# A change to a kernel

A Trainium2 kernel in Tile. Each change is traced through the code before it is run; then its result is given, and at the end why.

## The inputs

From the reference program:

~~~python
D_MODEL = 1024
BATCH = 1
SEQ = 256
DEPTH = 1
PLE_DIM = 256
EPS = 1e-6
SSD_HEADS = 16
SSD_HEAD_DIM = 64
SSD_INNER = SSD_HEADS * SSD_HEAD_DIM
SSD_GROUPS = 2
SSD_STATE = 64
SSD_CONV = 4
SSD_CHUNK = 128
SSD_CONV_CH = SSD_INNER + 2 * SSD_GROUPS * SSD_STATE
ATT_HEADS = 16
ATT_HEAD_DIM = 64
ATT_INNER = ATT_HEADS * ATT_HEAD_DIM
MOBA_BLOCK = 256
MOBA_TOPK = 3
MOBA_QCHUNK = 16
ROPE_THETA = 10000.0
IN_SPLITS = (SSD_INNER, SSD_CONV_CH, SSD_HEADS, ATT_INNER, ATT_INNER, ATT_INNER, D_MODEL, D_MODEL)
IN_WIDTH = 7440
N_GROUPS = 4
EXPERTS_PER_GROUP = 8
TOPK_IN_GROUP = 2
D_EXPERT = 256
kernel_name = "hybrid_ssd_moba_hiermoe_block"
~~~

The reference program's inputs, by name, type and shape:

~~~text
x: float32 [1, 256, 1024]
p: float32 [1, 1, 256, 256]
positions: int32 [1, 256]
attn_norm_w: float32 [1, 1024]
w_in: float32 [1, 1024, 7440]
conv_w: float32 [1, 4, 1280]
conv_b: float32 [1, 1280]
dt_bias: float32 [1, 16]
a_log: float32 [1, 16]
d_skip: float32 [1, 16]
ssd_norm_w: float32 [1, 1024]
w_ssd_out: float32 [1, 1024, 1024]
w_attn_out: float32 [1, 1024, 1024]
w_out: float32 [1, 1024, 1024]
moe_norm_w: float32 [1, 1024]
w_router_group: float32 [1, 1024, 4]
b_router_group: float32 [1, 4]
w_router_expert: float32 [1, 1024, 32]
b_router_expert: float32 [1, 32]
w_exp_gate: float32 [1, 4, 8, 1024, 256]
w_exp_up: float32 [1, 4, 8, 1024, 256]
w_exp_down: float32 [1, 4, 8, 256, 1024]
ple_norm_w: float32 [1, 1024]
w_ple: float32 [1, 256, 1024]
w_ple_gate: float32 [1, 1024, 1024]
final_norm_w: float32 [1024]
~~~

## The kernel

This version passes the check below. Parts that the changes do not touch are left out, as marked.

~~~python
from collections import deque
import numpy as np
import concourse.bass as bass
import concourse.tile as tile
from concourse import mybir
from concourse.bass import ds
F32 = mybir.dt.float32
F32R = mybir.dt.float32r
BF16 = mybir.dt.bfloat16
I32 = mybir.dt.int32
U32 = mybir.dt.uint32
AF = mybir.ActivationFunctionType
OP = mybir.AluOpType
AX = mybir.AxisListType
ET = mybir.EngineType
PSUM = bass.MemoryType.PSUM
DRAM = bass.MemoryType.DRAM
P = 128
D = 1024
S = 256
NT = S // P
NK = D // P
NE = 32
CAP = 32
PREFETCH = {171: 5, 100: 2, 170: 1, 130: 3, 108: 1, 155: 5}
SPLIT_AHEAD = 2
SPLIT_UNTIL = 56
LOAD_AHEAD = 4
LOAD_UNTIL = 26
NPRE = 22
FIRST = 1
SCORES_FIRST = 200
NT1 = ((6, 0), (7, 0))
OUT_ACT = 384
GU_ORDER = {(7, 1): ((0, 1, 2), (3,))}
EARLY_SPLITS = 5
SPLIT_FIRST = 260
PLE_AT = 72
EMBED_AT = 6
MAXOV = 16
EPS = 1e-6
NPAGE = 24
NQUART = 4
BIG = -1.0e30
MAGIC = 12582912.0
IN_CHUNKS = (
# ... lines 47 to 52 left out
def columns(widths):
    at, o = {}, 0
    for n, w in widths:
        at[n] = (o, w)
        o += w
    return at, o
CST, CSTW = columns((("slot1", 32), ("io32", 32), ("gid", 32), ("io16", 16), ("eid", 1), ("r32", 8)))
PAR, PARW = columns((("mnw", 8), ("pnw", 8), ("br", 36), ("even", 8)))
EARLY, EARLYW = columns((("triu", 128), ("zero", 128), ("cmask", 128), ("ones", 128), ("invf", 32),
                         ("cw", 40), ("cb", 10), ("snw", 8), ("dskip", 8), ("alog", 16), ("dtb", 16)))
CSAW = EARLY["cw"][0]
def two_over_pi_parts():
# ... lines 65 to 69 left out
    for _ in range(6):
# ... lines 71 to 74 left out
        e -= 11
    return parts
def split_row_blocks(w, cols):
    out = []
    for c0, cw in cols:
        for h in range(2):
            out.append(w[h * 512:(h + 1) * 512, c0:c0 + cw].reshape(4, P, cw).transpose(1, 0, 2).reshape(-1))
    return np.concatenate(out)
def rows_apart(w):
    e, r, c = w.shape
    return np.ascontiguousarray(w.reshape(e, r // P, P, c).transpose(0, 2, 1, 3)).reshape(e, r, c)
def feature_cols(v):
    return v.reshape(-1, P).T
def lay_out(a):
    half = [(0, 512), (512, 512)]
    c = np.zeros((P, CSTW), np.float32)
    ca = np.zeros((P, CSAW), np.float32)
    i = np.arange(P)
    def put(n, v):
        m, d = (CST, c) if n in CST else (EARLY, ca)
        d[:, m[n][0]:m[n][0] + m[n][1]] = v
    put("triu", i[:, None] <= i[None, :])
    put("ones", 1.0)
    put("cmask", np.where(i[None, :] <= i[:, None], 0.0, BIG))
    put("invf", 10000.0 ** (-np.arange(32) / 32))
    put("slot1", np.arange(1, 33))
    put("io32", np.arange(32))
    put("gid", np.arange(32) // 8)
    put("io16", np.arange(16))
    put("eid", i[:, None])
    put("r32", CAP * np.arange(1, 9))
    f = lambda n: np.asarray(a[n])[0]
    every = lambda v: np.broadcast_to(v, (P, len(v)))
    par = np.concatenate([
        feature_cols(f("moe_norm_w")),
        feature_cols(f("ple_norm_w")),
        every(np.concatenate([f("b_router_group"), f("b_router_expert")])),
        np.zeros((P, 8), np.float32),
    ], axis=1)
    par1 = np.concatenate([
        np.concatenate([feature_cols(f("conv_w")[t]) for t in range(4)], axis=1),
        feature_cols(f("conv_b")),
        feature_cols(f("ssd_norm_w")),
        feature_cols(np.repeat(f("d_skip"), 64)),
        every(f("a_log")),
        every(f("dt_bias")),
    ], axis=1)
    wr = np.concatenate([f("w_router_group"), f("w_router_expert")], axis=1)
    return {
        "ident": np.eye(P, dtype=np.float32),
        "cst": c,
        "rank_c": np.concatenate([i[:, None] < i[None, :], np.ones((P, P))], axis=1).astype(mybir.dt.np(BF16)),
        "csa": ca,
        "par": np.ascontiguousarray(par),
        "par1": np.ascontiguousarray(par1),
        "x": np.asarray(a["x"])[0],
        "p": np.asarray(a["p"])[0, 0],
        "pos": np.ascontiguousarray(np.asarray(a["positions"])[0].reshape(NT, P).T),
        "anw": f("attn_norm_w")[None],
        "fnw": np.asarray(a["final_norm_w"])[None],
        "wr": np.ascontiguousarray(wr.reshape(NK, P, 36).transpose(1, 0, 2)),
        "w_in": split_row_blocks(f("w_in"), [(c0, cw) for _, c0, cw in IN_CHUNKS]),
        "w_so": split_row_blocks(f("w_ssd_out"), half),
        "w_ao": split_row_blocks(f("w_attn_out"), half),
        "w_o": split_row_blocks(f("w_out"), half),
        "w_pg": split_row_blocks(f("w_ple_gate"), half),
        "w_ple": f("w_ple"),
        "w_g": rows_apart(f("w_exp_gate").reshape(NE, D, 256)),
        "w_u": rows_apart(f("w_exp_up").reshape(NE, D, 256)),
        "w_d": rows_apart(f("w_exp_down").reshape(NE, 256, D)),
    }
def build(tc, nc, A, out):
    from contextlib import ExitStack
    with ExitStack() as ctx:
        ctx.enter_context(tc.manual_schedule(engines={ET.SP}))
        emit(ctx, tc, nc, A, out)
def emit(ctx, tc, nc, A, out):
    V, SC, PE, G, SP = nc.vector, nc.scalar, nc.tensor, nc.gpsimd, nc.sync
    kp = ctx.enter_context(tc.tile_pool(name="keep", bufs=1))
    sm = ctx.enter_context(tc.tile_pool(name="small", bufs=2))
    pgp = ctx.enter_context(tc.tile_pool(name="pages", bufs=NPAGE))
    qp = ctx.enter_context(tc.tile_pool(name="quarter", bufs=NQUART))
    psp = ctx.enter_context(tc.tile_pool(name="psum", bufs=1, space=PSUM))
    drp = ctx.enter_context(tc.tile_pool(name="dram", bufs=1, space=DRAM))
    def pg(shape, name, dt=F32):
        return pgp.tile([P] + shape, dt, tag="pg", name=name)
    def qt(shape, name, dt=F32):
        return qp.tile([P] + shape, dt, tag="qt", name=name)
    def acc(name, n=2):
        return [psp.tile([P, 512], F32, tag="acc", name=f"{name}_{i}", bufs=4) for i in range(n)]
    def ps1(shape, name, parts=P, dt=F32):
        return psp.tile([parts] + shape, dt, tag="s", name=name, bufs=2)
    def ps2(shape, name, parts=P, dt=F32):
        return psp.tile([parts] + shape, dt, tag="pt", name=name, bufs=1)
    def ps3(shape, name, parts=P):
        return psp.tile([parts] + shape, F32, tag="o", name=name, bufs=1)
    mm = lambda o, l, r, start, stop: PE.matmul(o, l, r, start=start, stop=stop, skip_group_check=True)
    def mmh(o, l, r, start, stop):
        with tc.high_priority(offset=FIRST):
            mm(o, l, r, start, stop)
    def late(f):
        return lambda *a, **k: tc.keep_in_program_order(f(*a, **k))
    cst = kp.tile([P, CSTW], F32, name="cst")
    par = kp.tile([P, PARW], F32, name="par")
    C = lambda n: cst[:, CST[n][0]:CST[n][0] + CST[n][1]]
    R = lambda n: par[:, PAR[n][0]:PAR[n][0] + PAR[n][1]]
    x_sb = pg([NT, D], "x_sb")
    early = pg([2048], "early")
    E_ = lambda n: early[:, EARLY[n][0]:EARLY[n][0] + EARLY[n][1]]
    eo = [EARLYW]
    def et(shape, parts=P):
        n = int(np.prod(shape))
        a = early[0:parts, eo[0]:eo[0] + n]
        eo[0] += n
        assert eo[0] <= 2048
        if len(shape) == 1:
            return a
        names = "abcd"[:len(shape)]
        return a.rearrange(f"p ({' '.join(names)}) -> p {' '.join(names)}", **dict(zip(names, shape)))
    xn = pg([NT, D], "xn")
    spread = lambda n: bass.AP(tensor=A[n].tensor, offset=A[n].offset, ap=[[0, P], [1, D]])
    ident = kp.tile([P, P], F32, name="ident")
# ... lines 197 to 215 left out
    def w_load(b):
        n, h, src, off, cw = blocks[b]
        t = pg([4, cw], f"wr{b}")
        raws[b] = t
        tf = t.rearrange("p k c -> p (k c)")
        for o, n in ((0, 2 * cw), (2 * cw, 2 * cw)) if b == 0 else ((0, 4 * cw),):
            SP.dma_start(tf[:, o:o + n], bass.AP(tensor=A[src].tensor, offset=A[src].offset + off + o,
                                                 ap=[[4 * cw, P], [1, n]]))
            if b == 0 and o == 0:
                SP.dma_start(x_sb[:, 1, :], A["x"][P:2 * P, :])
    def split(hi, lo, raw, pieces, scales=None):
        n = raw.shape[1]
        if scales is not None:
            for i in range(n):
                sc = scales[:, i:i + 1]
                SC.activation(hi[:, i], raw[:, i], AF.Copy, scale=sc)
                V.scalar_tensor_tensor(lo[:, i], raw[:, i], sc, hi[:, i].bitcast(F32), op0=OP.mult, op1=OP.subtract)
            return
        st = n // pieces
        for i in range(pieces):
            split_rows(hi, lo, raw, slice(i * st, (i + 1) * st))
    def split_rows(hi, lo, raw, s):
        SC.copy(hi[:, s], raw[:, s])
        V.tensor_tensor(lo[:, s], raw[:, s], hi[:, s].bitcast(F32), op=OP.subtract)
    def w_split(b):
        cw = blocks[b][4]
        his[b], los[b] = pg([4, cw], f"wh{b}", F32R), pg([4, cw], f"wl{b}", F32R)
        with tc.high_priority(offset=SPLIT_FIRST if b > 2 else 1):
            split(his[b], los[b], raws.pop(b), 2)
    w_load(0)
    w_load(1)
    pos_i = kp.tile([P, NT], I32, name="pos_i")
    SP.dma_start(pos_i, A["pos"])
    rank_c = kp.tile([P, 2 * P], BF16, name="rank_c")
# ... lines 250 to 254 left out
    mhalf = kp.tile([P, 4], F32, name="mhalf")
    G.memset(mhalf, -0.5)
    def rms_inv(ss, n, scale, eps, name, E=V):
        v = sm.tile([P, n], F32, name="v" + name, tag="rv")
        r = sm.tile([P, n], F32, name="r" + name, tag="rr")
        E.tensor_scalar(v, ss, scale, eps, op0=OP.mult, op1=OP.add)
        G.tensor_tensor(r, v, mhalf[:, 0:n], op=OP.pow)
        return r
    hT_hi, hT_lo = pg([NK, S], "hT_hi", F32R), pg([NK, S], "hT_lo", F32R)
    inv1 = {}
    def norm_factor(t):
        if t == 0:
            ss = sm.tile([P, 2], F32, name="ss0")
# ... lines 268 to 270 left out
            tot = sm.tile([P, 1], F32, name="tot0")
            V.tensor_tensor(tot, ss[:, 0:1], ss[:, 1:2], op=OP.add)
        else:
# ... lines 274 to 276 left out
            tot = sm.tile([P, 1], F32, name="tot1")
            SC.activation(pg([D], "sq1"), x_sb[:, t, :], AF.Square, accum_out=tot)
        inv1[t] = rms_inv(tot, 1, 1.0 / D, EPS, f"a{t}")
    def norm_scale(t):
        for j in range(2):
            s = slice(512 * j, 512 * j + 512)
            if t:
                SC.activation(xn[:, t, s], xn[:, t, s], AF.Copy, scale=inv1[t])
            else:
                V.scalar_tensor_tensor(xn[:, t, s], x_sb[:, t, s], inv1[t], anb[:, s], op0=OP.mult, op1=OP.mult)
    def norm_transpose(t, j, between=lambda: None):
        ts_ = slice(t * P, (t + 1) * P)
        pt = ps1([4, P], f"hTp{t}{j}")
        for k4 in range(4):
            k = 4 * j + k4
            PE.transpose(pt[:, k4, :], xn[:, t, k * P:(k + 1) * P], ident)
        between()
        ks = slice(4 * j, 4 * j + 4)
        SC.copy(hT_hi[:, ks, ts_], pt)
        V.tensor_tensor(hT_lo[:, ks, ts_], pt, hT_hi[:, ks, ts_].bitcast(F32), op=OP.subtract)
    start = tc.manual_schedule(engines={ET.PE, ET.Activation, ET.DVE})
    start.__enter__()
    def row_splits(b):
        his[b], los[b] = (pg([4, blocks[b][4]], f"w{i}{b}", F32R) for i in "hl")
        rows = iter(range(4))
        def some_rows():
            i = next(rows)
            split_rows(his[b], los[b], raws[b], slice(i, i + 1))
            if i == 3:
                raws.pop(b)
        return some_rows
# ... lines 308 to 316 left out
    CW = lambda tap, f: cwh[:, tap * 10 + f:tap * 10 + f + 1]
    CB = lambda f: cwh[:, 40 + f:41 + f]
    trig = {}
    def emit_trig():
        W = NT * 32
# ... lines 322 to 327 left out
        posf = sm.tile([P, NT], F32, name="posf", tag="posf")
# ... lines 329 to 336 left out
        V.tensor_scalar(rd, pr, MAGIC, MAGIC, op0=OP.add, op1=OP.subtract)
        V.tensor_tensor(pr, pr, rd, op=OP.subtract)
# ... lines 339 to 341 left out
        V.tensor_scalar(r2, q, MAGIC, MAGIC, op0=OP.add, op1=OP.subtract)
        V.tensor_tensor(q, q, r2, op=OP.subtract)
# ... lines 344 to 346 left out
        for i, dst in enumerate((cs, sn)):
# ... lines 348 to 351 left out
    T = {}
# ... lines 353 to 394 left out
    def ensure(b, ahead=None):
        if ahead is None:
            ahead = SPLIT_AHEAD if b < SPLIT_UNTIL else 1
        while splitted[0] <= min(b + ahead, len(blocks) - 1):
            while loaded[0] <= min(splitted[0] + (LOAD_AHEAD if b < LOAD_UNTIL else 1), len(blocks) - 1):
                w_load(loaded[0])
                loaded[0] += 1
            w_split(splitted[0])
            splitted[0] += 1
    def conv_silu(ps, raw, u, f0, nf, name):
        for i in range(nf // 2):
            SC.copy(raw[:, 2 * i:2 * i + 2], ps[i])
        for f in range(nf):
            SC.activation(u[:, f, :], ps[f // 2][:, f % 2, :], AF.Identity, scale=CW(3, f0 + f), bias=CB(f0 + f))
        for f in range(nf):
            for d in (1, 2, 3):
                V.scalar_tensor_tensor(u[:, f, d:S], raw[:, f, 0:S - d], CW(3 - d, f0 + f), u[:, f, d:S],
                                       op0=OP.mult, op1=OP.add)
        SC.activation(raw, u, AF.Tanh)
        V.scalar_tensor_tensor(u, raw, 1.0, u, op0=OP.add, op1=OP.mult)
    def ev_bc():
        ssd_s = pg([4, 512], "ssd_s")
        T["ssd_s"] = ssd_s
        raw = ssd_s[:, 0].rearrange("p (f s) -> p f s", f=2)
        T["bc"] = ssd_s[:, 1].rearrange("p (f s) -> p f s", f=2)
        conv_silu(T.pop("ps_bc"), raw, T["bc"], 8, 2, "bc")
    def ev_x(c):
        if c == 0:
            T["xraw"] = pg([NK, S], "xraw")
            T["xs"] = pg([NK, S], "xsT")
        s = slice(4 * c, 4 * c + 4)
        conv_silu(T.pop(f"ps_x{c}"), T["xraw"][:, s], T["xs"][:, s], 4 * c, 4, f"x{c}")
        if c == 1:
            T.pop("xraw")
# ... lines 429 to 446 left out
    def ev_z(c):
        ps = T.pop(f"ps_z{c}")
        if c == 0:
            T["gz"] = pg([NK, S], "gz")
        for i in range(2):
            g = T["gz"][:, 4 * c + 2 * i:4 * c + 2 * i + 2]
            SC.activation(g, ps[i], AF.Tanh, scale=0.5)
            V.scalar_tensor_tensor(g, g, 1.0, ps[i], op0=OP.add, op1=OP.mult)
    def ev_g(n, c):
        ps = T.pop(f"ps_{n}{c}")
        if c == 0:
            T["t" + n] = pg([NK, S], "t" + n)
        for i in range(2):
            SC.activation(T["t" + n][:, 4 * c + 2 * i:4 * c + 2 * i + 2], ps[i], AF.Tanh, scale=0.5)
# ... lines 461 to 466 left out
        SC.activation(u, ab, AF.Exp, scale=-1.0)
        V.tensor_scalar(d, u, 2.0, None, op0=OP.add)
        V.reciprocal(d, d)
        V.tensor_tensor(s, u, d, op=OP.mult)
        V.tensor_tensor(z, s, s, op=OP.mult)
# ... lines 472 to 474 left out
        V.scalar_tensor_tensor(q, q, 2.0, s, op0=OP.add, op1=OP.mult)
# ... lines 476 to 482 left out
    def ssd():
# ... lines 484 to 501 left out
        scr = drp.tile([16, NT, P], F32, name="scr")
        SP.dma_start(scr, acT)
        LT = []
# ... lines 505 to 534 left out
        XC = pg([NT, D], "XC")
# ... lines 536 to 557 left out
        for _ in range(4):
# ... lines 559 to 579 left out
    def ssd_norm():
# ... lines 581 to 591 left out
        sc_ = sm.tile([P, 4], F32, name="ssqc", bufs=1)
        V.tensor_copy(sc_.rearrange("p (g t) -> p g t", g=2), pss[:, :, :, 0])
        inv = rms_inv(sc_, 4, 1.0 / 512, 4 * EPS, "ssd")
        for _ in range(3):
# ... lines 596 to 612 left out
        dst = pg([NK, S], f"rT{w}")
# ... lines 614 to 634 left out
    def attention():
# ... lines 636 to 638 left out
        def scores(f):
# ... lines 640 to 649 left out
            m, nm, su = (sm.tile([P, 4], F32, name=f"{n}{f}", tag=n, bufs=3) for n in ("m", "nm", "su"))
# ... lines 651 to 667 left out
        def trans(h):
            pt = ps2([3, P], f"eT{h}")
            for j in range(3):
                PE.transpose(pt[:, j, :], ex[h][:, j * P:(j + 1) * P], ident)
            (SC.copy if h % 2 else V.tensor_copy)(ex[h].rearrange("p (a b) -> p a b", a=3), pt)
        def pv(f):
            o = ps3([S], f"o{f}")
            for j in range(2):
                for hh in (1, 0):
                    h = 2 * f + hh
                    r = (0, S) if j == 0 else (S, 3 * P)
                    i = mm(o[64 * hh:64 * hh + 64, j * P:S], v[:, j, 64 * h:64 * h + 64], ex[h][:, r[0]:r[1]],
                           j == 0, j == 1)
                    if (j, hh) != (0, 1):
                        tc.keep_in_program_order(i)
            del ex[2 * f], ex[2 * f + 1]
            SC.copy(OT_hi[:, f, :], o)
            V.tensor_tensor(OT_lo[:, f, :], o, OT_hi[:, f, :].bitcast(F32), op=OP.subtract)
        for f in range(9):
# ... lines 687 to 697 left out
        T["OT_hi"], T["OT_lo"] = OT_hi, OT_lo
    EW = {}
    PG_ORDER = [(0, 0), (0, 1), (1, 0), (1, 1)]
    pgraw, tail = [], {}
    nload = [0]
    def expert_load(e, w):
        if w == "d":
            t = pg([2, D], f"wd{e}")
            SP.dma_start(t, A["w_d"][e].rearrange("(p c) d -> p c d", c=2))
        else:
            t = pg([NK, 256], f"w{w}{e}")
            SP.dma_start(t, A["w_" + w][e].rearrange("(p k) f -> p k f", k=NK))
        EW[w, e] = t
    def ple_load():
        tail["wple"] = pg([2, D], "wple")
        SP.dma_start(tail["wple"], A["w_ple"].rearrange("(k p) d -> p k d", p=P))
    def rows_load():
        page = pg([D + 2 * NT * 256], "rows")
        tail["pin"] = page[:, 0:NT * 256].rearrange("p (t f) -> p t f", t=NT)
        SP.dma_start(tail["pin"], A["p"].rearrange("(t p) f -> p t f", p=P))
        tail["fnw"] = page[:, NT * 256:NT * 256 + D]
        tail["pT"] = page[:, NT * 256 + D:].rearrange("p (k s) -> p k s", k=2)
        SP.dma_start(tail["fnw"], spread("fnw"))
    def ple_gate_load(kh, c):
        raw = pg([4, 512], f"pgr{kh}{c}")
        SP.dma_start(raw.rearrange("p k c -> p (k c)"),
                     bass.AP(tensor=A["w_pg"].tensor, offset=A["w_pg"].offset + (2 * c + kh) * P * 2048,
                             ap=[[2048, P], [1, 2048]]))
        pgraw.append(raw)
    queue = deque((expert_load, 4 * q + j, w) for q in range(NE // 4) for w in "gud" for j in range(4))
    queue.insert(PLE_AT, (ple_load,))
    queue.insert(PLE_AT, (rows_load,))
    queue.extend((ple_gate_load, kh, c) for kh, c in PG_ORDER)
    def prefetch(n):
        for _ in range(min(n, len(queue))):
            f, *a = queue.popleft()
            f(*a)
            nload[0] += 1
    sides = deque()
    def step(n=1):
        for _ in range(n):
            while sides:
                try:
                    next(sides[0])
                    break
                except StopIteration:
                    sides.popleft()
    step_no = [0]
    PRE = PREFETCH
    def tick():
        step()
        step_no[0] += 1
        prefetch(PRE.get(step_no[0], 0))
    def run(gen):
        for _ in gen:
            tick()
    b = 0
    T["dtv"] = kp.tile([P, NT, 16], F32, name="dtv")
# ... lines 756 to 817 left out
    V.tensor_tensor(wrw[:, :, 0:36], wrw[:, :, 0:36], R("mnw")[:, :, None].to_broadcast([P, NK, 36]), op=OP.mult)
# ... lines 819 to 842 left out
    lg = kp.tile([P, NT, 40], F32, name="lg")
    G.memset(lg[:, :, 4:8], BIG)
    mk = kp.tile([P, NT, NE], BF16, name="mk")
    comb = kp.tile([P, NT, NE], F32, name="comb")
    rk1 = kp.tile([P, NT, NE], F32, name="rk1")
    fac = kp.tile([P, NT, 2], F32, name="fac")
    nov_i = kp.tile([1, 1], I32, name="nov")
    def tn(shape, name, dt=F32, bufs=2):
        return sm.tile([P] + shape, dt, name=name, tag=name.rstrip("01"), bufs=bufs)
    half = lambda c: slice(512 * c, 512 * c + 512)
    ssm = [kp.tile([P, 2 + t], F32, name=f"ssm{t}") for t in range(NT)]
    xmT, plg, invm, top = {}, {}, {}, {}
    def x_mid(t, a, n):
        s = slice(a, a + n)
        V.scalar_tensor_tensor(x_sb[:, t, s], psos[t, a][:, 0:n], 0.5, x_sb[:, t, s],
                               op0=OP.mult, op1=OP.add)
    def x_square(t, a, n, i):
        SC.activation(qt([n], f"sqm{t}{i}"), x_sb[:, t, a:a + n], AF.Square, accum_out=ssm[t][:, i:i + 1])
    def x_trans(t, k0, n):
        pt = ps1([n, P], f"xmT{t}{k0}")
        for i in range(n):
            PE.transpose(pt[:, i, :], x_sb[:, t, (k0 + i) * P:(k0 + i + 1) * P], ident)
        xT = qt([n, P], f"xmTs{t}{k0}")
        SC.copy(xT, pt)
        for i in range(n):
            xmT[t, k0 + i] = xT[:, i]
    def x_logits(t, ks):
        if ks[0] == 0:
            plg[t] = (ps2 if t else ps3)([64], f"plg{t}")
        for k in ks:
            mm(plg[t], xmT.pop((t, k)), wrw[:, k, :], k == 0, k == NK - 1)
    def x_inv(t):
        sst = tn([1], f"sst{t}")
        V.tensor_reduce(sst, ssm[t], axis=AX.X, op=OP.add)
        invm[t] = rms_inv(sst, 1, 1.0 / D, EPS, f"m{t}")
    def x_fac(t):
        V.tensor_scalar(fac[:, t, 0:1], invm[t], 0.5, None, op0=OP.mult)
        V.scalar_tensor_tensor(fac[:, t, 1:2], invm[t], 0.5, invm[t], op0=OP.mult, op1=OP.mult)
# ... lines 881 to 904 left out
    def rank(t):
        prk = (ps2 if t else ps3)([NE], f"prk{t}")
        if t:
            mm(prk, onesb, mk[:, 0, :], True, False)
        mm(prk, trisb, mk[:, t, :], t == 0, True)
        V.scalar_tensor_tensor(rk1[:, t, :], prk, 1.0, mk[:, t, :], op0=OP.add, op1=OP.mult)
    def combine(t):
        g8, e8, oh1, oh2 = top[t]
        ng = tn([1], f"ng{t}")
        V.tensor_scalar(ng, g8[:, 0:1], -1.0, None, op0=OP.mult)
        d2 = tn([1], f"dd{t}")
        V.tensor_tensor(d2, e8[:, 1:2], e8[:, 0:1], op=OP.subtract)
        ge, gs = tn([4], f"ge{t}"), tn([1], f"gs{t}")
        SC.activation(ge, lg[:, t, 0:4], AF.Exp, bias=ng, accum_out=gs)
        SC.activation(d2, d2, AF.Exp)
        yield
        V.tensor_tensor(oh2, mk[:, t, :], oh1, op=OP.subtract)
        yield
        x_fac(t)
        yield
        V.scalar_tensor_tensor(gs, d2, 1.0, gs, op0=OP.add, op1=OP.mult)
        yield
        V.reciprocal(gs, gs)
        V.scalar_tensor_tensor(oh2, oh2, d2, oh1, op0=OP.mult, op1=OP.add)
        yield
        V.tensor_scalar(comb[:, t, :], oh2, gs, None, op0=OP.mult)
    def weave(*gens):
        gens = list(gens)
        while gens:
            for g in list(gens):
                try:
                    next(g)
                except StopIteration:
                    gens.remove(g)
    def count_rounds():
# ... lines 940 to 949 left out
        for _ in range(4):
            yield
        V.tensor_reduce(total, pm, axis=AX.X, op=OP.add)
        yield
        V.tensor_copy(nov_i, total)
        yield
    def select(sel, q, t):
        V.tensor_tensor(sel[:, t], rk1[:, t, 4 * q:4 * q + 4, None].to_broadcast([P, 4, CAP]),
                        C("slot1")[:, None, :].to_broadcast([P, 4, CAP]), op=OP.is_equal)
    def new_sel(q):
        return sm.tile([P, NT, 4, CAP], F32, name=f"sel{q}", tag="sel", bufs=2)
    def flat(sel, t):
        return sel[:, t].rearrange("p e c -> p (e c)")
    def gather_tiles(n, name):
        return [a[:, 0:4 * n].rearrange("p (k n) -> p k n", k=4) for a in acc("gat" + name)]
    def gather_mm(pgts, t, rhs):
        for k in range(NK):
            mm(pgts[k // 4][:, k % 4, :], x_sb[:, t, k * P:(k + 1) * P], rhs, t + k % 4 == 0, t == NT - 1)
    def gather_out(dst, pgts, ks, E):
        k, n = ks[0], len(ks)
        o = pgts[k // 4][:, k % 4:k % 4 + n]
        if E is V:
            V.tensor_tensor(dst[:, k:k + n, :], o, R("mnw")[:, k:k + n, None].to_broadcast(list(o.shape)), op=OP.mult)
        else:
            for i in range(n):
                SC.activation(dst[:, k + i, :], o[:, i], AF.Copy, scale=R("mnw")[:, k + i:k + i + 1])
    hTg = {}
    middle = tc.manual_schedule(engines={ET.PE, ET.Activation, ET.DVE, ET.Pool})
    middle.__enter__()
    ensure(b + 2), ensure(b + 3)
    out_proj(1, 0, 0, 512, range(4))
    x_mid(0, 0, 512)
# ... lines 982 to 990 left out
    out_proj(1, 1, 0, 512, (2, 3))
    his.pop(b + 2), los.pop(b + 2)
    x_logits(0, range(8))
    x_mid(1, 0, 512)
    x_square(1, 0, 512, 0)
    first = choose(0)
    for _ in range(5):
# ... lines 998 to 1005 left out
    out_proj(1, 1, 768, 256, (2, 3))
    his.pop(b + 3), los.pop(b + 3)
    mT = None
    x_mid(1, 768, 256)
# ... lines 1010 to 1014 left out
    x_logits(1, range(3, 8))
    sel = new_sel(0)
    select(sel, 0, 0)
    weave(choose(1))
    pgts = gather_tiles(P, "0")
    gather_mm(pgts, 0, flat(sel, 0))
    rank(1)
    select(sel, 0, 1)
    hT0 = pg([NK, 256], "hTg0")
    gather_mm(pgts, 1, flat(sel, 1))
    weave(combine(0))
    for k in (0, 4):
        gather_out(hT0[:, :, 0:P], pgts, (k, k + 1), V)
        gather_out(hT0[:, :, 0:P], pgts, (k + 2, k + 3), SC)
    hTg[0], hTg["page"] = (hT0[:, :, 0:P], sel), hT0
    weave(combine(1))
    prefetch(NPRE - nload[0])
    middle.__exit__(None, None, None)
    for _ in count_rounds():
        pass
    pgts = psos = wrw = None
    def gather(dst, rhs_of, n, name, E=V):
        pgts = gather_tiles(n, name)
        for t in range(NT):
            gather_mm(pgts, t, rhs_of(t))
        gather_out(dst, pgts, range(4), V)
        gather_out(dst, pgts, range(4, 8), E)
    def gather_quad(q):
        if q % 2 == 0:
            hTg["page"] = pg([NK, 256], f"hTg{q}")
        g, sel = hTg["page"][:, :, P * (q % 2):P * (q % 2) + P], new_sel(q)
        for t in range(NT):
            select(sel, q, t)
        gather(g, lambda t: flat(sel, t), P, str(q), SC)
        hTg[q] = g, sel
    def factors(sel, n, name):
        pf = ps3([2], "pf" + name, parts=n)
        for t in range(NT):
            mm(pf, sel(t), fac[:, t, :], t == 0, t == NT - 1)
        f = sm.tile([P, 2], F32, name="f" + name, tag="f", bufs=2)
        V.tensor_copy(f[0:n], pf)
        return f
    def hidden(pgu, f, n, name, filler=lambda: None):
        hq = qt([512], "hq" + name)
        hd = hq[:, 0:256]
        SC.activation(hd[0:n], pgu[:, 0:256], AF.Tanh, scale=f[0:n, 0:1])
        V.scalar_tensor_tensor(hd[0:n], hd[0:n], 1.0, pgu[:, 0:256], op0=OP.add, op1=OP.mult)
        V.scalar_tensor_tensor(hd[0:n], hd[0:n], f[0:n, 1:2], pgu[:, 256:512], op0=OP.mult, op1=OP.mult)
        filler()
        pt = ps2([2, n], "hdT" + name)
        for c in range(2):
            PE.transpose(pt[:, c, :], hd[0:n, c * P:(c + 1) * P], ident[0:n, 0:n])
        hT = hq[:, 256:512].rearrange("p (c n) -> p c n", c=2)
        SC.copy(hT[:, :, 0:n], pt)
        return hT
    def weights_T(sq, sw, n, name):
        pw = ps2([NT, P], "swT" + name, parts=n)
        for t in range(NT):
            PE.transpose(pw[:, t, :], sq[:, t * n:(t + 1) * n], ident)
        sw = sw.rearrange("p (t n) -> p t n", t=NT)
        SC.copy(sw[0:n], pw)
        return sw
    ys = []
    def scatter(sw, y, n, name):
        before = ys[0] if ys else x_sb
        if not ys:
            ys.append(pg([NT, D], "y_sb"))
        for t in range(NT):
            for c, po in enumerate(acc(f"sca{name}{t}")):
                s = slice(512 * c, 512 * c + 512)
                mm(po, sw[0:n, t, :], y[c][0:n], True, True)
                V.tensor_tensor(ys[0][:, t, s], before[:, t, s], po, op=OP.add)
    def combine_weights(q, sel):
        sq = qt([512], f"selw{q}")
        for t in range(NT):
            V.tensor_tensor(sq[:, t * P:(t + 1) * P].rearrange("p (e c) -> p e c", e=4), sel[:, t],
                            comb[:, t, 4 * q:4 * q + 4, None].to_broadcast([P, 4, CAP]), op=OP.mult)
        sw = weights_T(sq, sq[:, 256:512], P, str(q))
        return sw, factors(lambda t: flat(sel, t), P, str(q))
    def down(q, js, py, hT):
        for c in range(2):
            for n in range(2):
                for j in js:
                    mm(py[n][32 * j:32 * j + 32, :], hT[:, c, 32 * j:32 * j + 32],
                       EW["d", 4 * q + j][:, c, 512 * n:512 * n + 512], c == 0, c == 1)
        for j in js:
            EW.pop(("d", 4 * q + j))
    def quad(q, filler=lambda: None):
        if q:
            gather_quad(q)
        g, sel = hTg.pop(q)
        if q % 2:
            hTg.pop("page")
        es = range(4 * q, 4 * q + 4)
        pgu = ps1([512], f"gu{q}")
        for i, w in enumerate("gu"):
            if (q, i) == (7, 1):
                sw, f = combine_weights(q, sel)
            for js in GU_ORDER.get((q, i), ((0, 1, 2, 3),)):
                for k in range(NK):
                    for j in js:
                        mm(pgu[32 * j:32 * j + 32, 256 * i:256 * i + 256], g[:, k, 32 * j:32 * j + 32],
                           EW[w, 4 * q + j][:, k, :], k == 0, k == NK - 1)
                for j in js:
                    EW.pop((w, 4 * q + j))
                prefetch(len(js) - (q == 0 and i == 1))
        if q < 7:
            sw, f = combine_weights(q, sel)
        hT = hidden(pgu, f, P, str(q), filler)
        if q == 7:
            return sw, hT
        py = acc(f"py{q}")
        down(q, range(4), py, hT)
        prefetch(4)
        y = [qt([512], f"ye{q}{c}") for c in range(2)]
        for c in range(2):
            (V.tensor_copy if c else SC.copy)(y[c], py[c])
        scatter(sw, y, P, str(q))
    def overflow_rounds():
        nov = nc.values_load(nov_i, min_val=0, max_val=MAXOV - 1,
                             skip_runtime_bounds_check_because="512 choices fill at most 15 rounds beyond the first")
        with tc.For_i(0, nov, 1) as it:
            work = qt([512], "owork")
            pc = ps2([1], "ocnt", parts=NE)
            for t in range(NT):
# ... lines 1140 to 1154 left out
            V.tensor_tensor(oh, C("io16")[0:NE, None, :].to_broadcast([NE, 8, MAXOV]),
                            posr[:, :, None].to_broadcast([NE, 8, MAXOV]), op=OP.is_equal)
            V.tensor_tensor(oh, oh, ind[:, :, None].to_broadcast([NE, 8, MAXOV]), op=OP.mult)
            rhs, rhsb = work[0:NE, 16:16 + 2 * MAXOV], work[0:NE, 48:48 + MAXOV].bitcast(BF16)
            V.tensor_reduce(rhs[:, 0:MAXOV], oh.rearrange("p r i -> p i r"), axis=AX.X, op=OP.add)
            V.tensor_scalar(rhs[:, 0:MAXOV], rhs[:, 0:MAXOV], C("eid")[0:NE], None, op0=OP.mult)
            V.tensor_tensor(oh, oh, C("r32")[0:NE, :, None].to_broadcast([NE, 8, MAXOV]), op=OP.mult)
            V.tensor_reduce(rhs[:, MAXOV:2 * MAXOV], oh.rearrange("p r i -> p i r"), axis=AX.X, op=OP.add)
            V.tensor_copy(rhsb, rhs)
# ... lines 1164 to 1168 left out
            V.tensor_copy(lsi, pl[0:1, :])
            e = nc.values_load(lsi[0:1, ds(it, 1)], engines=[ET.SP, ET.DVE], min_val=0, max_val=NE - 1,
                               skip_runtime_bounds_check_because="an index of an expert")
            cur = sm.tile([P, NT, 2], F32, name="ocur", bufs=1)
            off = sm.tile([P, 1], F32, name="ooff", bufs=1)
            V.tensor_copy(off, lst[:, ds(it + MAXOV, 1)])
            V.tensor_copy(cur[:, :, 0:1], rk1[:, :, ds(e, 1)])
            V.tensor_copy(cur[:, :, 1:2], comb[:, :, ds(e, 1)])
            so = work[:, 128:128 + NT * CAP].rearrange("p (t c) -> p t c", t=NT)
            slots = work[:, 96:96 + CAP]
            V.tensor_scalar(slots, C("slot1"), off, None, op0=OP.add)
            for t in range(NT):
                V.tensor_scalar(so[:, t], slots, cur[:, t, 0:1], None, op0=OP.is_equal)
                V.tensor_scalar(work[:, 192 + t * CAP:192 + (t + 1) * CAP], so[:, t], cur[:, t, 1:2], None, op0=OP.mult)
            g = qt([NK, CAP], "ohTg")
            gather(g, lambda t: so[:, t], CAP, "o")
            pgu = ps1([512], "guo", parts=CAP)
            for i, w in enumerate(("w_g", "w_u")):
                for k2 in range(0, NK, 2):
                    ow = qt([2, 256], f"o{w}{k2}")
                    SP.dma_start(ow, A[w][ds(e, 1)].rearrange("a (p k) f -> p (a k) f", k=NK)[:, k2:k2 + 2, :])
                    for k in range(2):
                        mm(pgu[:, 256 * i:256 * i + 256], g[:, k2 + k, :], ow[:, k, :], k2 + k == 0, k2 + k == NK - 1)
            g = ow = None
            sw = weights_T(work[:, 192:192 + NT * CAP], work[:, 256:512], CAP, "o")
            f = factors(lambda t: so[:, t], CAP, "o")
            hT = hidden(pgu, f, CAP, "o")
            for n in range(2):
                s = slice(512 * n, 512 * n + 512)
                py = ps1([512], f"pyo{n}", parts=CAP)
                for c in range(2):
                    ow = qt([512], f"owd{n}{c}")
                    SP.dma_start(ow, A["w_d"][ds(e, 1)].rearrange("a (p c) d -> p (a c) d", c=2)[:, c, s])
                    mm(py, hT[:, c, 0:CAP], ow, c == 0, c == 1)
                ow = None
                y = qt([512], f"yo{n}")
                SC.copy(y[0:CAP], py)
                for t in range(NT):
                    po = acc(f"scao{n}{t}", 1)[0]
                    mm(po, sw[0:CAP, t, :], y[0:CAP], True, True)
                    V.tensor_tensor(ys[0][:, t, s], ys[0][:, t, s], po, op=OP.add)
    half = lambda c: slice(512 * c, 512 * c + 512)
    pe_ = {}
    def embed():
        pin, wple, pT = tail["pin"], tail.pop("wple"), tail["pT"]
        ppt = ps2([2, S], "ppT")
        for k in range(2):
            for t in range(NT):
                PE.transpose(ppt[:, k, t * P:(t + 1) * P], pin[:, t, k * P:(k + 1) * P], ident)
        SC.copy(pT, ppt)
        pe_[0] = pg([NT, D], "pemb")
        for t in range(NT):
            for c in range(2):
                pp = acc(f"pp{t}{c}", 1)[0]
                for k in range(2):
                    mm(pp, pT[:, k, t * P:(t + 1) * P], wple[:, k, half(c)], k == 0, k == 1)
                SC.activation(pe_[0][:, t, half(c)], pp, AF.Copy, scale=0.5)
    for q in range(7):
        if q == EMBED_AT:
            embed()
        quad(q)
    while len(queue) > 2:
        prefetch(1)
    y_sb = ys[0]
    pe_ = pe_[0]
    end = tc.manual_schedule(engines={ET.PE, ET.Activation, ET.DVE, ET.Pool})
    end.__enter__()
    po = {}
    def scatter7(t, c):
        po[t, c] = acc(f"sca7{t}{c}", 1)[0]
        mm(po[t, c], sw[:, t, :], y[c], True, True)
    def add7(t, c):
        V.tensor_tensor(y_sb[:, t, half(c)], y_sb[:, t, half(c)], po.pop((t, c)), op=OP.add)
    x3_hi, x3_lo = pg([NK, S], "x3_hi", F32R), pg([NK, S], "x3_lo", F32R)
    def x3_T(t, j):
        pt = ps1([4, P], f"x3T{t}{j}")
        for k4 in range(4):
            k = 4 * j + k4
            PE.transpose(pt[:, k4, :], y_sb[:, t, k * P:(k + 1) * P], ident)
        d = (slice(None), slice(4 * j, 4 * j + 4), slice(t * P, (t + 1) * P))
        return d, pt
    def x3_out(d, pt):
        SC.copy(x3_hi[d], pt)
        V.tensor_tensor(x3_lo[d], pt, x3_hi[d].bitcast(F32), op=OP.subtract)
    gw = {}
    def gate_hi(kh, c, rows):
        if (kh, c) not in gw:
            gw[kh, c] = [pg([4, 512], f"pg{i}{kh}{c}", F32R) for i in "hl"]
        raw = pgraw[PG_ORDER.index((kh, c))]
        for i in rows:
            SC.activation(gw[kh, c][0][:, i], raw[:, i], AF.Copy, scale=R("pnw")[:, 4 * kh + i:4 * kh + i + 1])
    def gate_lo(kh, c, rows):
        hi, lo = gw[kh, c]
        raw = pgraw[PG_ORDER.index((kh, c))]
        for i in rows:
            sc = R("pnw")[:, 4 * kh + i:4 * kh + i + 1]
            V.scalar_tensor_tensor(lo[:, i], raw[:, i], sc, hi[:, i].bitcast(F32), op0=OP.mult, op1=OP.subtract)
    def gate_rows(kh, c, rows):
        gate_hi(kh, c, rows)
        gate_lo(kh, c, rows)
    pgate = {}
    def ple_gate(t, a, n, kh, passes=((0, 1, 2),)):
        if (t, a) not in pgate:
            pgate[t, a] = acc(f"pgate{t}{a}", 1)[0] if a < 768 else ps3([512], "pgateq")
        o = pgate[t, a][:, 0:n]
        ts_, s = slice(t * P, (t + 1) * P), slice(a % 512, a % 512 + n)
        hi, lo = gw[kh, a // 512]
        for ps in passes:
            for k4 in range(4):
                k = 4 * kh + k4
                for p in ps:
                    mm(o, (x3_lo if p == 1 else x3_hi)[:, k, ts_], (lo if p == 2 else hi)[:, k4, s],
                       k == p == 0, k == NK - 1 and p == 2)
    inv3 = {}
    def inverse3(t):
        ss = tn([1], f"ss3{t}")
        SC.activation(junk[:, t], y_sb[:, t, :], AF.Square, accum_out=ss)
        inv = rms_inv(ss, 1, 1.0 / D, EPS, f"p{t}")
        inv3[t] = tn([1], f"hinv{t}")
        V.tensor_scalar(inv3[t], inv, 0.5, None, op0=OP.mult)
    fnw = tail["fnw"]
    fin, ssf, fac3 = {}, {}, {}
    def gated(t, a, n):
        if t not in fin:
            fin[t], ssf[t] = pg([2, D], f"fin{t}"), []
        SC.activation(fin[t][:, 0, a:a + n], pgate[t, a][:, 0:n], AF.Tanh, scale=inv3[t])
    def add_gated(t, a, n, between=lambda: None):
        s = slice(a, a + n)
        th = fin[t][:, 0, s]
        V.scalar_tensor_tensor(th, th, 1.0, pe_[:, t, s], op0=OP.add, op1=OP.mult)
        between()
        V.tensor_tensor(y_sb[:, t, s], y_sb[:, t, s], th, op=OP.add)
    def squares(t, a, n):
        s = slice(a, a + n)
        ssf[t].append(tn([1], f"ssf{t}{a}", F32, 1))
        SC.activation(fin[t][:, 0, s], y_sb[:, t, s], AF.Square, accum_out=ssf[t][-1])
    def mean_square(t, i):
        u = tn([1], f"vf{t}{i}")
        V.tensor_scalar(u, ssf[t][i], 1.0 / D, fac3[t] if i else EPS, op0=OP.mult, op1=OP.add)
        fac3[t] = u
    def out_factor(t):
        r = tn([1], f"rf{t}")
        G.tensor_tensor(r, fac3[t], mhalf[:, 0:1], op=OP.pow)
        return r
    def times_fnw(t, a, n, E):
        s = slice(a, a + n)
        E.tensor_tensor(fin[t][:, 1, s], y_sb[:, t, s], fnw[:, s], op=OP.mult)
    def put_out(t, inv):
        for s in (slice(0, OUT_ACT), slice(OUT_ACT, D)):
            o = fin[t][:, 0, s]
            if s.start:
                V.tensor_scalar(o, fin[t][:, 1, s], inv, None, op0=OP.mult)
            else:
                SC.activation(o, fin[t][:, 1, s], AF.Copy, scale=inv)
            SP.dma_start(out[t * P:(t + 1) * P, s], o)
    sw, hT = quad(7)
    py = acc("py7")
    down(7, (0, 1, 2), py, hT)
    down(7, (3,), py, hT)
    hT = None
    y = [qt([512], f"ye7{c}") for c in range(2)]
    SC.copy(y[0], py[0])
    V.tensor_copy(y[1], py[1])
    for c in range(2):
        for t in range(NT):
            scatter7(t, c)
            add7(t, c)
    gate_hi(0, 0, range(4))
    end.__exit__(None, None, None)
    sw = y = None
    overflow_rounds()
    prefetch(2)
    end = tc.manual_schedule(engines={ET.PE, ET.Activation, ET.DVE, ET.Pool})
    end.__enter__()
    d00 = x3_T(0, 0)
    d10 = x3_T(1, 0)
    x3_out(*d00)
    gate_lo(0, 0, (0, 1))
# ... lines 1347 to 1394 left out
def kernel(**inputs):
    import concourse.bacc as bacc
    from concourse.bass_utils import run_bass_kernel_spmd
    nc = bacc.Bacc("TRN2", target_bir_lowering=False, num_devices=1)
    arrays = lay_out(inputs)
    aps = {n: nc.dram_tensor("in_" + n, v.shape, mybir.dt.from_np(v.dtype), kind="ExternalInput").ap()
           for n, v in arrays.items()}
    out = nc.dram_tensor("out", (S, D), F32, kind="ExternalOutput").ap()
    with tile.TileContext(nc, schedule_with_timeline_sim=True) as tc:
        build(tc, nc, aps, out)
    r = run_bass_kernel_spmd(nc, [{"in_" + n: np.ascontiguousarray(v) for n, v in arrays.items()}], core_ids=[0])
    return r.results[0]["out"].reshape(1, S, D)
~~~

## The check

Each version is built for the chip and then run in the instruction-level simulator with its race detector on. The run must end, and the outputs must be finite and agree with the reference within bounds. A version can fail by a data race, a semaphore race, a deadlock, NaN or inf, wrong values, a read of memory that it has not written, or a refusal by the build. The simulator fills memory that was never written with NaN and refuses most reads of bytes that still belong to an earlier tile. Tile gives a tile its slot at its first write; tiles of one tag take their slots in the order in which the code first writes them, while other ready work may be reordered; a deadlock over slots is found when the kernel is built.

## Change 1, to the kernel above

~~~diff
--- before.py
+++ after.py
@@ -22,12 +22,12 @@
 NK = D // P
 NE = 32
 CAP = 32
-PREFETCH = {171: 5, 100: 2, 170: 1, 130: 3, 108: 1, 155: 5}
+PREFETCH = {100: 2, 108: 1, 130: 4, 140: 2, 150: 2, 158: 1, 168: 1, 170: 1, 171: 5}
 SPLIT_AHEAD = 2
-SPLIT_UNTIL = 56
+SPLIT_UNTIL = 32
 LOAD_AHEAD = 4
 LOAD_UNTIL = 26
-NPRE = 22
+NPRE = 23
 FIRST = 1
 SCORES_FIRST = 200
 NT1 = ((6, 0), (7, 0))
@@ -85,6 +85,9 @@
     return np.ascontiguousarray(w.reshape(e, r // P, P, c).transpose(0, 2, 1, 3)).reshape(e, r, c)
 def feature_cols(v):
     return v.reshape(-1, P).T
+def halves_apart(w):
+    e, r, c = w.shape
+    return np.ascontiguousarray(w.reshape(e, 2, P, 2, c // 2).transpose(0, 2, 3, 1, 4)).reshape(e, 2 * r, c // 2)
 def lay_out(a):
     half = [(0, 512), (512, 512)]
     c = np.zeros((P, CSTW), np.float32)
@@ -141,7 +144,7 @@
         "w_ple": f("w_ple"),
         "w_g": rows_apart(f("w_exp_gate").reshape(NE, D, 256)),
         "w_u": rows_apart(f("w_exp_up").reshape(NE, D, 256)),
-        "w_d": rows_apart(f("w_exp_down").reshape(NE, 256, D)),
+        "w_d": halves_apart(f("w_exp_down").reshape(NE, 256, D)),
     }
 def build(tc, nc, A, out):
     from contextlib import ExitStack
@@ -701,13 +704,15 @@
     pgraw, tail = [], {}
     nload = [0]
     def expert_load(e, w):
-        if w == "d":
-            t = pg([2, D], f"wd{e}")
-            SP.dma_start(t, A["w_d"][e].rearrange("(p c) d -> p c d", c=2))
+        if w[0] == "d":
+            if w != "d1":
+                EW["d", e] = pg([4, 512], f"wd{e}")
+            r = slice(2 * int(w[1]), 2 * int(w[1]) + 2) if w[1:] else slice(0, 4)
+            SP.dma_start(EW["d", e][:, r], A["w_d"][e].rearrange("(p r) d -> p r d", r=4)[:, r])
         else:
             t = pg([NK, 256], f"w{w}{e}")
             SP.dma_start(t, A["w_" + w][e].rearrange("(p k) f -> p k f", k=NK))
-        EW[w, e] = t
+            EW[w, e] = t
     def ple_load():
         tail["wple"] = pg([2, D], "wple")
         SP.dma_start(tail["wple"], A["w_ple"].rearrange("(k p) d -> p k d", p=P))
@@ -725,9 +730,12 @@
                              ap=[[2048, P], [1, 2048]]))
         pgraw.append(raw)
     queue = deque((expert_load, 4 * q + j, w) for q in range(NE // 4) for w in "gud" for j in range(4))
+    for _ in range(4):
+        queue.pop()
+    queue.extend((expert_load, NE - 4 + j, w) for w in ("d0", "d1") for j in range(4))
     queue.insert(PLE_AT, (ple_load,))
     queue.insert(PLE_AT, (rows_load,))
-    queue.extend((ple_gate_load, kh, c) for kh, c in PG_ORDER)
+    queue.extend((ple_gate_load, kh, c) for kh, c in PG_ORDER[:2])
     def prefetch(n):
         for _ in range(min(n, len(queue))):
             f, *a = queue.popleft()
@@ -969,10 +977,10 @@
         k, n = ks[0], len(ks)
         o = pgts[k // 4][:, k % 4:k % 4 + n]
         if E is V:
-            V.tensor_tensor(dst[:, k:k + n, :], o, R("mnw")[:, k:k + n, None].to_broadcast(list(o.shape)), op=OP.mult)
+            V.tensor_tensor(dst(k, k + n), o, R("mnw")[:, k:k + n, None].to_broadcast(list(o.shape)), op=OP.mult)
         else:
             for i in range(n):
-                SC.activation(dst[:, k + i, :], o[:, i], AF.Copy, scale=R("mnw")[:, k + i:k + i + 1])
+                SC.activation(dst(k + i, k + i + 1)[:, 0], o[:, i], AF.Copy, scale=R("mnw")[:, k + i:k + i + 1])
     hTg = {}
     middle = tc.manual_schedule(engines={ET.PE, ET.Activation, ET.DVE, ET.Pool})
     middle.__enter__()
@@ -1020,13 +1028,13 @@
     gather_mm(pgts, 0, flat(sel, 0))
     rank(1)
     select(sel, 0, 1)
-    hT0 = pg([NK, 256], "hTg0")
+    hT0 = [qt([4, P], f"hTg0{i}") for i in range(2)]
     gather_mm(pgts, 1, flat(sel, 1))
     weave(combine(0))
     for k in (0, 4):
-        gather_out(hT0[:, :, 0:P], pgts, (k, k + 1), V)
-        gather_out(hT0[:, :, 0:P], pgts, (k + 2, k + 3), SC)
-    hTg[0], hTg["page"] = (hT0[:, :, 0:P], sel), hT0
+        gather_out(lambda a, b: hT0[a // 4][:, a % 4:a % 4 + b - a], pgts, (k, k + 1), V)
+        gather_out(lambda a, b: hT0[a // 4][:, a % 4:a % 4 + b - a], pgts, (k + 2, k + 3), SC)
+    hTg[0] = (lambda k: hT0[k // 4][:, k % 4]), sel
     weave(combine(1))
     prefetch(NPRE - nload[0])
     middle.__exit__(None, None, None)
@@ -1040,13 +1048,13 @@
         gather_out(dst, pgts, range(4), V)
         gather_out(dst, pgts, range(4, 8), E)
     def gather_quad(q):
-        if q % 2 == 0:
+        if q == 1 or q % 2 == 0:
             hTg["page"] = pg([NK, 256], f"hTg{q}")
         g, sel = hTg["page"][:, :, P * (q % 2):P * (q % 2) + P], new_sel(q)
         for t in range(NT):
             select(sel, q, t)
-        gather(g, lambda t: flat(sel, t), P, str(q), SC)
-        hTg[q] = g, sel
+        gather(lambda a, b: g[:, a:b], lambda t: flat(sel, t), P, str(q), SC)
+        hTg[q] = (lambda k: g[:, k]), sel
     def factors(sel, n, name):
         pf = ps3([2], "pf" + name, parts=n)
         for t in range(NT):
@@ -1091,14 +1099,14 @@
                             comb[:, t, 4 * q:4 * q + 4, None].to_broadcast([P, 4, CAP]), op=OP.mult)
         sw = weights_T(sq, sq[:, 256:512], P, str(q))
         return sw, factors(lambda t: flat(sel, t), P, str(q))
-    def down(q, js, py, hT):
+    def down(q, n, py, hT):
         for c in range(2):
-            for n in range(2):
-                for j in js:
-                    mm(py[n][32 * j:32 * j + 32, :], hT[:, c, 32 * j:32 * j + 32],
-                       EW["d", 4 * q + j][:, c, 512 * n:512 * n + 512], c == 0, c == 1)
-        for j in js:
-            EW.pop(("d", 4 * q + j))
+            for j in range(4):
+                mm(py[n][32 * j:32 * j + 32, :], hT[:, c, 32 * j:32 * j + 32],
+                   EW["d", 4 * q + j][:, 2 * n + c, :], c == 0, c == 1)
+        if n:
+            for j in range(4):
+                EW.pop(("d", 4 * q + j))
     def quad(q, filler=lambda: None):
         if q:
             gather_quad(q)
@@ -1113,7 +1121,7 @@
             for js in GU_ORDER.get((q, i), ((0, 1, 2, 3),)):
                 for k in range(NK):
                     for j in js:
-                        mm(pgu[32 * j:32 * j + 32, 256 * i:256 * i + 256], g[:, k, 32 * j:32 * j + 32],
+                        mm(pgu[32 * j:32 * j + 32, 256 * i:256 * i + 256], g(k)[:, 32 * j:32 * j + 32],
                            EW[w, 4 * q + j][:, k, :], k == 0, k == NK - 1)
                 for j in js:
                     EW.pop((w, 4 * q + j))
@@ -1124,7 +1132,7 @@
         if q == 7:
             return sw, hT
         py = acc(f"py{q}")
-        down(q, range(4), py, hT)
+        down(q, 0, py, hT), down(q, 1, py, hT)
         prefetch(4)
         y = [qt([512], f"ye{q}{c}") for c in range(2)]
         for c in range(2):
@@ -1181,7 +1189,7 @@
                 V.tensor_scalar(so[:, t], slots, cur[:, t, 0:1], None, op0=OP.is_equal)
                 V.tensor_scalar(work[:, 192 + t * CAP:192 + (t + 1) * CAP], so[:, t], cur[:, t, 1:2], None, op0=OP.mult)
             g = qt([NK, CAP], "ohTg")
-            gather(g, lambda t: so[:, t], CAP, "o")
+            gather(lambda a, b: g[:, a:b], lambda t: so[:, t], CAP, "o")
             pgu = ps1([512], "guo", parts=CAP)
             for i, w in enumerate(("w_g", "w_u")):
                 for k2 in range(0, NK, 2):
@@ -1198,7 +1206,7 @@
                 py = ps1([512], f"pyo{n}", parts=CAP)
                 for c in range(2):
                     ow = qt([512], f"owd{n}{c}")
-                    SP.dma_start(ow, A["w_d"][ds(e, 1)].rearrange("a (p c) d -> p (a c) d", c=2)[:, c, s])
+                    SP.dma_start(ow, A["w_d"][ds(e, 1)].rearrange("a (p r) d -> p (a r) d", r=4)[:, 2 * n + c, :])
                     mm(py, hT[:, c, 0:CAP], ow, c == 0, c == 1)
                 ow = None
                 y = qt([512], f"yo{n}")
@@ -1227,7 +1235,7 @@
         if q == EMBED_AT:
             embed()
         quad(q)
-    while len(queue) > 2:
+    while queue:
         prefetch(1)
     y_sb = ys[0]
     pe_ = pe_[0]
@@ -1323,21 +1331,19 @@
             SP.dma_start(out[t * P:(t + 1) * P, s], o)
     sw, hT = quad(7)
     py = acc("py7")
-    down(7, (0, 1, 2), py, hT)
-    down(7, (3,), py, hT)
-    hT = None
     y = [qt([512], f"ye7{c}") for c in range(2)]
-    SC.copy(y[0], py[0])
-    V.tensor_copy(y[1], py[1])
     for c in range(2):
+        down(7, c, py, hT)
+        (V.tensor_copy if c else SC.copy)(y[c], py[c])
         for t in range(NT):
             scatter7(t, c)
             add7(t, c)
+    hT = None
     gate_hi(0, 0, range(4))
     end.__exit__(None, None, None)
     sw = y = None
     overflow_rounds()
-    prefetch(2)
+    ple_gate_load(*PG_ORDER[2]), ple_gate_load(*PG_ORDER[3])
     end = tc.manual_schedule(engines={ET.PE, ET.Activation, ET.DVE, ET.Pool})
     end.__enter__()
     d00 = x3_T(0, 0)
~~~

### Trace

1. The diff, hunk by hunk.
- Constants: `PREFETCH` is respread, `SPLIT_UNTIL` goes 56 to 32, `NPRE` goes 22 to 23. They act on tag "pg" (24 slots).
- `halves_apart` and `"w_d"`: the DRAM layout of the down weights becomes (32, 512, 512).
- `expert_load`: "d" tiles become `[4, 512]`; "d0"/"d1" fill halves.
- `queue`: the last four "d" entries become eight half loads; two gate loads leave.
- `gather_out`: `dst` becomes a function.
- `hT0`: one page becomes two quarter tiles (tag "qt", 4 slots).
- `gather_quad`: quad 1 takes its own page.
- `down`: one output half per call; callers change, as does the `g(k)` operand.
- Overflow: new indexing of `w_d`, and a lambda for `gather`.
- Tail: `while queue`, quad 7 order, two direct `ple_gate_load` calls.

2. Layout of `w_d`. `reshape(e, 2, P, 2, c // 2).transpose(0, 2, 3, 1, 4)` gives axes e, p, n, c, 512. Row 4p + 2n + c therefore holds weight row 128c + p, columns 512n to 512n+511. `"(p r) d -> p r d", r=4` puts that at r = 2n + c, which is what `EW["d", 4 * q + j][:, 2 * n + c, :]` reads. `hT[:, c]` holds hidden features 128c + p. The overflow slice `[:, 2 * n + c, :]` is `[128, 512]`, equal to `ow`. Values agree.

3. Half loads. For "d0", `w != "d1"` allocates and `slice(0, 2)` is filled; for "d1", `slice(2, 4)` of the same tile. Half n reads r = 2n and 2n+1, so `down(7, 0)` needs d0 and `down(7, 1)` needs d1. For "d", `w[1:]` is empty and `slice(0, 4)` covers all. For "g" and "u" the `EW[w, e] = t` line is now inside the else branch. Every byte read is written.

4. Queue length. 96 - 4 + 8 + 2 + 2 = 104. Loads: 23 at the end of `middle`, 11 in quad 0 (4 + 3 + 4), 12 in each of quads 1 to 6, so 23 + 11 + 72 = 106, past 104. All loads are issued by the end of quad 6. The gates at `PG_ORDER[2]` and `[3]` are appended to `pgraw` afterwards, so `PG_ORDER.index` still matches.

5. Quarter slots in quad 0. Live: `hTg00`, `hTg01`, `selw0`, `hq0`, which is four. `ye00` and `ye01` are the fifth and sixth. The last readers of the two `hTg0` tiles are the gate and up matmuls, which come before `ye00` is written. Could the name `hT0`, still bound in `emit`, keep the slots? A release depends on a tile's accessors. The kernel before the change supports this. There `hT0` was a page and also stayed bound. When quad 2 wrote `hTg2`, `x_sb`, `y_sb` and 45 - 24 = 21 loaded tiles were live; with `hTg2` that is 24. A page kept by the name would make 25 against 24 slots, yet that version builds. So the binding does not hold the slot, and quad 0 gets its `ye` tiles.

6. `gather_out` with functions. `dst(k, k + n)` yields `[128, n, 128]` for quad 0: for k = 4, `hT0[1][:, 0:2]`; for k + 2 = 6, `hT0[1][:, 2:4]`. The scalar path takes `dst(k + i, k + i + 1)[:, 0]`, `[128, 128]`. No slice crosses a tile. `g(k)[:, 32j:32j+32]` has 32 columns. Operands are SBUF outputs with one PSUM tensor input, legal by the Trainium skill's PSUM page, which allows a VectorE instruction one tensor input from PSUM.

7. Page slots, middle to quad 0. `pgp` has `NPAGE = 24`. `prefetch(NPRE - nload[0])` brings the loads to exactly 23, since the `PREFETCH` entries total 19. With `x_sb`, that is 24 pages, and `hT0` no longer uses one. All of these loads are pages.

Quad 0, one line at a time:
- gates: four pages freed, `prefetch(4)`: 27 loaded, 23 outstanding;
- ups: four freed, `prefetch(len(js) - (q == 0 and i == 1))` gives 3: 30 loaded, 22 outstanding;
- down: four freed, `prefetch(4)`: 34 loaded, 22 outstanding;
- `scatter` first writes `y_sb`: `x_sb` + `y_sb` + 22 = 24. It just fits.

8. Quad 1 begins with `gather_quad(1)`. `if q == 1 or q % 2 == 0:` allocates `hTg["page"] = pg([NK, 256], "hTg1")`, first written by `gather_out`. Is a slot free?
- `x_sb`: read by `gather_mm` in this quad and later ones, live.
- `y_sb`: accumulated by every later `scatter`, live.
- Loads: 34 issued, 12 used by quad 0. The 22 left are the 12 tiles of quad 1 and ten of quad 2.

That is 24 live and `hTg1` is the 25th. Before the change quad 1 reused half of `hT0`'s page: `x_sb`, `y_sb`, that page and 33 - 12 = 21 loads made 24.

9. Can anything free a page before `hTg1` is written? The first candidates are quad 1's gate tiles. Their last readers are the matmuls `mm(pgu[...], g(k)[...], EW[w, 4 * q + j][:, k, :], ...)`, whose `g` is `hTg1` itself. Quad 2's tiles wait for quad 2, after it. `x_sb` and `y_sb` outlive both. Could `hTg1` be written ahead of the 34th load, leaving the load to wait? Tiles of one tag are first written in code order, and the `prefetch(4)` of quad 0 precedes quad 1; `SP` also runs its loads in program order. So load 34 takes the 24th slot, `hTg1` waits for a release behind its own readers, and the cycle is closed. The count uses printed lines only.

10. Remaining places. Under the new `PREFETCH`, loads by tick 150 are 11 against 6. Live pages there depend on left-out parts (`attention`, `ssd`, `out_proj`), so no total can be formed, though the smaller `SPLIT_UNTIL` frees pages. In quad 7, `py[0]` is copied out before `down(7, 1)`, and the halves are separate "acc" tiles. The tail gate loads come after the overflow loop and are read only by later gate rows.

11. Weighing. Layout, half loads, indices and quarter slots hold. Page pressure does not: removing `hT0`'s page was paid for by a 23rd prefetch, but quad 1 now needs a page of its own while quad 0 gives back no more loads than before. Twenty-five pages are needed from 24 slots, on every schedule that keeps the tag's order. The forecast is a slot deadlock found when the kernel is built.

Verdict before the run: it deadlocks (chance of passing: 7 in 100).

### Result

The version deadlocked.

~~~text
DeadlockException: Deadlock detected!
Tile hTg1_3376 (needed by I-3398, InstTensorTensor from kernel.py::980) is waiting for a slot of tag 'pg' of pool 'pages' (bufs=24); all of that tag's slots are held by wd4_3215, wd5_3217, wd6_3219, wd7_3267, wd8_3355, wd9_3357, wg10_3273, wg11_3307, wg4_2936, wg5_2950, wg6_2975, wg7_2977, wg8_3269, wg9_3271, wu10_3351, wu11_3353, wu4_2979, wu5_2981, wu6_2983, wu7_3213, wu8_3309, wu9_3311, x_sb_76, y_sb_3363.
Tile sel4_3886 (needed by I-3887, InstTensorTensor from kernel.py::965) is waiting for a slot of tag 'sel' of pool 'small' (bufs=2); all of that tag's slots are held by sel2_3547, sel3_3716.
Tile f3_3833 (needed by I-3834, InstTensorCopy from kernel.py::1063) is waiting for a slot of tag 'f' of pool 'small' (bufs=2); all of that tag's slots are held by f1_3494, f2_3664.
If the tiles on a line above must be live at the same time, raise bufs= for their tag or give some of them another tag.
  line 1409, in kernel: with tile.TileContext(nc, schedule_with_timeline_sim=True) as tc:
~~~

## Trying a fix

Steps 8 and 9 found it: "hTg1_3376" is the 25th page behind the holders "x_sb_76", "y_sb_3363" and 22 weight tiles, through "wg11_3307". Quad 0 must issue one load fewer. Cutting it there keeps the change's "NPRE = 23", which only fills the page that "hTg0" gave up.

~~~diff
--- before.py
+++ after.py
@@ -1126,5 +1126,5 @@
                 for j in js:
                     EW.pop((w, 4 * q + j))
-                prefetch(len(js) - (q == 0 and i == 1))
+                prefetch(len(js) - (q == 0))
         if q < 7:
             sw, f = combine_weights(q, sel)
~~~

Quad 0 now loads 3, 3 and 4, so 33 are issued and 21 remain after its 12 are used. With x_sb, y_sb and hTg1 that makes 24 pages. Later quads replace 12 with 12, as before the change, and 33 + 72 = 105 still covers the queue of 104. The main risk is a fault in the later quads or the tail that the deadlock hid; the printed counts and layouts there hold. Chance of passing: 88 in 100.

The patched version passed the check.

The run confirms the page count and that the build and check pass; the patched version was not run on a chip. The patch cures the fault and keeps the change, but gives up one load ahead in quad 0. "Quad 0 must issue one load fewer" is too strong: `NPRE = 22` would also give 33, untried. "Later quads replace 12 with 12" fails in quad 6: 93 are issued before it, so 11 of 104 remain. The 22 weight tiles do not end with "wg11_3307": in queue order the last of them is "wd9_3357", which is load 34.

## Why change 1 failed

The rule that decides the case comes from the statement of the check: tiles of one tag take their slots in code order. A page comes free only after its last access, so, once all slots of the tag are held, a new page whose readers must run before any held page can be released never gets its slot. Before the change, quad 1 asked for no page: it wrote the other half of the one that `hT0` already held.

On a chip. The build stops while the instructions are being ordered, so no program exists and nothing reaches a chip.

The trace in hindsight. The forecast of a slot deadlock at build was right, and steps 7 to 9 decided it. Step 9 misnames one slot: load 34 makes 23 live pages with `x_sb`, and `y_sb`, first written in the `scatter` after that load, takes the 24th. The wait of `hTg1` is the same. Step 5's doubt, whether the bound `hT0` keeps quarter slots, is settled for the check: the patched version leaves that binding in place and passes. The waits on `sel` and `f` in the message likely followed from the stalled quad 1, since the patched version changes neither tag. In step 10 the page load before `middle` rested on left-out parts; the patched version keeps `PREFETCH`, `SPLIT_UNTIL` and `NPRE` as the change set them, so they build there.

To carry over. When a change moves a tile into its own slot of a shared tag or raises a prefetch count, add up the live tiles at that tile's first write, and check whether the first tile that could be released is read by an instruction that needs the new one.
